# A change to a kernel

A Trainium2 kernel in Tile. Each change is traced through the code before it is run; then its result is given, and at the end why.

## The inputs

From the reference program:

~~~python
D_MODEL = 1024
BATCH = 1
SEQ = 256
DEPTH = 2
GRID_W = 64
CTX_LEN = 256
MIX = 256
N_BRANCH = 4
RET_HEADS = 4
RET_HEAD_DIM = MIX // RET_HEADS
CHUNK = 128
POOL_WINDOWS = (2, 4, 8, 16)
POOL_GROUP = MIX // len(POOL_WINDOWS)
FFT_GROUPS = 4
FFT_GROUP_DIM = MIX // FFT_GROUPS
D_FF = -(-8 * D_MODEL // (3 * 256)) * 256
IN_WIDTH = 9 * MIX + N_BRANCH * D_MODEL
ROPE_BASE = 10000.0
EPS = 1e-6
kernel_name = 'hybrid_retention_conv_fourier_pool_dit_block'
_drawn_inputs = setup_inputs
def setup_inputs(seed: int = 0) -> dict:
    key = jax.random.key(seed)
    ks = jax.random.split(key, 16)
    nrm = lambda k, shape, s: jax.random.normal(k, shape, jnp.float32) * s
    base_decay = jnp.asarray(np.log(2.0 ** (5 + np.arange(RET_HEADS)) - 1.0).astype(np.float32))
    return {
        'x': nrm(ks[0], (BATCH, SEQ, D_MODEL), 1.0),
        'c': nrm(ks[1], (BATCH, D_MODEL), 1.0),
        'ctx': nrm(ks[2], (BATCH, CTX_LEN, D_MODEL), 1.0),
        'c_ctx': nrm(ks[3], (D_MODEL,), 1.0),
        'w_mod': nrm(ks[4], (DEPTH, D_MODEL, 6 * D_MODEL), 0.5 * D_MODEL ** -0.5),
        'b_mod': nrm(ks[5], (DEPTH, 6 * D_MODEL), 0.02),
        'norm_g': 1.0 + nrm(ks[6], (DEPTH, 4, D_MODEL), 0.02),
        'w_in': nrm(ks[7], (DEPTH, D_MODEL, IN_WIDTH), D_MODEL ** -0.5),
        'ret_decay': base_decay[None, None, :] + nrm(ks[8], (DEPTH, 2, RET_HEADS), 0.1),
        'conv_w': nrm(ks[9], (DEPTH, 3, MIX), 3 ** -0.5),
        'pool_w': nrm(ks[10], (DEPTH, len(POOL_WINDOWS), POOL_GROUP, POOL_GROUP), POOL_GROUP ** -0.5),
        'pool_scale': 1.0 + nrm(ks[11], (DEPTH, MIX), 0.02),
        'w_branch': nrm(ks[12], (DEPTH, N_BRANCH, MIX, D_MODEL), MIX ** -0.5),
        'w_o': nrm(ks[13], (DEPTH, D_MODEL, D_MODEL), D_MODEL ** -0.5),
        'ffn_w_up': nrm(ks[14], (DEPTH, D_MODEL, 2 * D_FF), D_MODEL ** -0.5),
        'ffn_w_down': nrm(ks[15], (DEPTH, D_FF, D_MODEL), D_FF ** -0.5),
    }
def setup_inputs(seed=0):
    import zlib
    import numpy as np
    out = dict(_drawn_inputs(seed))
    spreads = {}
    factors = {}
    for name, (base, spread) in spreads.items():
        noise = np.random.default_rng([zlib.crc32(name.encode()), seed]).standard_normal(out[name].shape)
        drawn = base * np.exp(spread * noise) if base else spread * noise
        out[name] = __import__('jax').numpy.asarray(drawn.astype(out[name].dtype))
    for name, factor in factors.items():
        out[name] = (out[name] * factor).astype(out[name].dtype)
    return out
~~~

## The kernel

This version passes the check below. Parts that the changes do not touch are left out, as marked.

~~~python
from contextlib import ExitStack
from functools import partial
import concourse.bass as bass
import concourse.tile as tile
from concourse import mybir
from concourse._compat import with_exitstack
F32 = mybir.dt.float32
F32R = mybir.dt.float32r
BF16 = mybir.dt.bfloat16
AF = mybir.ActivationFunctionType
ALU = mybir.AluOpType
AX = mybir.AxisListType
PSUM = bass.MemoryType.PSUM
DRAM = bass.MemoryType.DRAM
P = 128
D = 1024
KC = D // P
SEQ = 256
MIX = 256
HEADS = 4
DH = 64
NBR = 4
DFF = 2816
NF = DFF // P
DEPTH = 2
EPS = 1e-6
LOG2E = 1.4426950408889634
VROW = 528
PIECE = 33
MOD_ORDER = (0, 2, 1, 3, 6, 8, 7, 9, 4, 5, 10, 11)
Q, K, V, G, BG, CG, XV, FU, PU, GATE = 0, 2, 4, 6, 8, 10, 12, 14, 16, 18
KEEP = 4
class Block:
    def __init__(self, src, name, n=1024, split=True):
        self.src, self.name, self.n, self.split = src, name, n, split
        self.raw = self.hi = self.lo = None
        self.done = False
class Step:
    def __init__(self, blocks, fn, free=None, tick=True):
        self.blocks, self.fn, self.tick = blocks, fn, tick
        self.free = blocks if free is None else free
class Weights:
    RAW, RING, AHEAD = 3, 4, 2
    def __init__(self, nc, raw, ring, blocks):
        self.nc, self.rawp, self.ring = nc, raw, ring
        self.blocks = blocks
        self.rung = [b for b in blocks if b.split]
        n = 0
        for i, b in enumerate(blocks):
            b.at, b.nth = i, n
            n += b.split
        self.loaded = self.cut = 0
        self.ahead, self.upto = self.AHEAD, 0
    def _load(self):
        b = self.blocks[self.loaded]
        old = self.blocks[self.loaded - self.RAW] if self.loaded >= self.RAW else None
        if old is not None and not (old.hi is not None if old.split else old.done):
            return False
        b.raw = self.rawp.tile([P, 1280], F32, tag="raw", name=f"raw_{b.name}")[:, : b.n]
        self.nc.sync.dma_start(b.raw, b.src)
        self.loaded += 1
        return True
    def _split(self):
        b = self.blocks[self.cut]
        if b.split:
            if b.nth >= self.RING and not self.rung[b.nth - self.RING].done:
                return False
            b.hi = self.ring.tile([P, 1280], F32R, tag="hi", name=f"hi_{b.name}")[:, : b.n]
            b.lo = self.ring.tile([P, 1280], F32R, tag="lo", name=f"lo_{b.name}")[:, : b.n]
            self.nc.scalar.activation(b.hi, b.raw, AF.Copy)
            self.nc.vector.tensor_tensor(b.lo, b.raw, b.hi.bitcast(F32), op=ALU.subtract)
        self.cut += 1
        return True
    def _due(self, upto):
        b = self.blocks[self.cut]
        return not b.split or b.nth <= self.blocks[upto].nth + self.ahead
    def pump(self, blocks):
        upto = self.upto = max([self.upto] + [b.at for b in blocks])
        more = True
        while more:
            more = False
            while self.loaded < len(self.blocks) and self._load():
                more = True
            while self.cut < self.loaded and self._due(upto) and self._split():
                more = True
        assert not blocks or self.cut > upto, (self.cut, upto)
@with_exitstack
def kernel_body(ctx: ExitStack, tc: tile.TileContext, a: dict, out: bass.AP):
    ctx.enter_context(tc.manual_schedule())
    nc = tc.nc
    def pool(name, bufs=1, stack=ctx, **kw):
        return stack.enter_context(tc.tile_pool(name=name, bufs=bufs, reuse_waits="tile", **kw))
    cst = pool("cst")
    dram = pool("scr", space=DRAM)
    sm = pool("sm", 4)
    md = pool("md")
    hp = pool("hp")
    rawp = pool("rawp", Weights.RAW)
    ring = pool("ring", Weights.RING)
    ps_a = pool("ps_a", 4, space=PSUM)
    ps_b = pool("ps_b", 3, space=PSUM)
    ps_m = pool("ps_m", 1, space=PSUM)
    banks = {"a": ps_a, "b": ps_b, "m": ps_m}
    def bank(tag, name, shape=None):
        t = banks[tag].tile([P, 512], F32, tag=tag, name=name)
        return t if shape is None else cut(t, shape)
    def cut(t, shape):
        n = 1
        for x in shape:
            n *= x
        t = t[:, :n]
        if len(shape) == 2:
            t = t.rearrange("p (a b) -> p a b", b=shape[1])
        if len(shape) == 3:
            t = t.rearrange("p (a b c) -> p a b c", b=shape[1], c=shape[2])
        return t
    def load(pl, shape, src, name, eng=None, **kw):
        t = pl.tile(shape, F32, name=name, **kw)
        (eng or nc.sync).dma_start(t, src)
        return t
    def split(hi, lo, src):
        nc.scalar.activation(hi, src, AF.Copy)
        nc.vector.tensor_tensor(lo, src, hi.bitcast(F32), op=ALU.subtract)
    def mm3(ps, st, mv, first, last):
        nc.tensor.matmul(ps, lhsT=st[0], rhs=mv[0], start=first, stop=False)
        nc.tensor.matmul(ps, lhsT=st[0], rhs=mv[1], start=False, stop=False)
        nc.tensor.matmul(ps, lhsT=st[1], rhs=mv[0], start=False, stop=last)
    sides = []
    def tick(n=2):
        for g in sides[:n]:
            sides.remove(g)
            if next(g, "end") != "end":
                sides.append(g)
# ... lines 134 to 137 left out
    mhalf = cst.tile([P, 4], F32, name="mhalf")
    nc.vector.memset(mhalf, -0.5)
    two = cst.tile([P, 2 * PIECE], F32, name="two")
    nc.vector.memset(two, 2.0)
    cs = cst.tile([P, KC, 32], F32, name="cs")
    nc.vector.memset(cs, 0.0)
    csig = cst.tile([P, 2, KC], F32, name="csig")
    nc.scalar.activation(csig, cin, AF.Sigmoid)
    nc.vector.tensor_tensor(cs[:, :, 0:2].rearrange("p k s -> p s k"), cin, csig, op=ALU.mult)
    bcol = load(cst, [P, DEPTH, 4, KC], a["b_col"], "bcol", nc.scalar)
    gcol = load(cst, [P, DEPTH, 2, KC], a["g_col"], "gcol", nc.scalar)
    chan = load(cst, [P, DEPTH, 2, 4], a["chan"], "chan", nc.scalar)
    bsel = load(cst, [P, 2], a["c_bsel"], "bsel", nc.scalar)
    rd = load(cst, [P, 18], a["ret"], "rd", nc.scalar)
    e12 = load(cst, [P, 2, 2 * PIECE], a["c_e12"], "e12", nc.scalar)
    kexp = load(cst, [P, 2, 2], a["c_kexp"], "kexp", nc.scalar)
    mods = {}
    gscr = dram.tile([DEPTH, P, 512], F32, name="gscr")
    def mod_mm(l, g, k, half, raw):
        if (l, g) not in mods:
            mods[l, g] = bank("m", f"modps{l}{g}")
        ps = mods[l, g]
        for j in range(2):
            q = 2 * half + j
            nc.tensor.matmul(
                ps[32 * q : 32 * q + 32, :],
                lhsT=cs[:, k, :],
                rhs=raw[:, j * 512 : (j + 1) * 512],
                start=(k == 0),
                stop=(k == KC - 1),
            )
    def mod_tiles(l, g):
        return [cst.tile([P, 2, KC], F32, name=f"{n}{l}{g}") for n in ("am", "sh")]
    def mod_cols(l, g, half, tiles, rows):
        pt = bank("b", f"modt{l}{g}{half}", [4, 64])
        hs = slice(64 * half, 64 * half + 64)
        for cb in range(4):
            nc.tensor.transpose(pt[:, cb, :], rows[hs, cb * P : (cb + 1) * P], ident[hs, hs])
        am, sh = tiles
        ks = slice(4 * half, 4 * half + 4)
        for s in range(2):
            b = [bcol[:, l, 2 * g + kind, ks] for kind in range(2)]
            nc.vector.tensor_tensor(sh[:, s, ks], pt[:, :, s], b[0], op=ALU.add)
            nc.vector.tensor_tensor(am[:, s, ks], pt[:, :, 32 + s], b[1], op=ALU.add)
            nc.vector.scalar_tensor_tensor(
                am[:, s, ks], am[:, s, ks], 1.0, gcol[:, l, g, ks], op0=ALU.add, op1=ALU.mult
            )
    def mod_end(l, g):
        if g < 2:
            rows = md.tile([P, 512], F32, tag="rows", name="modrows")
            nc.scalar.activation(rows, mods[l, g], AF.Copy)
            yield
            tiles = mod_tiles(l, g)
            for half in range(2):
                mod_cols(l, g, half, tiles, rows)
            mods[l, g] = tiles
        else:
            rows = load(md, [P, 512], a["b_row"][l], "brow", tag="rows")
            gain = load(md, [P, 512], a["g_row"][l], "gain", tag="gain")
            nc.vector.tensor_tensor(rows, mods[l, g], rows, op=ALU.add)
            nc.vector.tensor_tensor(rows, rows, gain, op=ALU.mult)
            nc.sync.dma_start(gscr[l], rows)
            yield
    def mod_steps(l, g):
        res = []
        for k in range(KC):
            bl = [Block(a["w_mod"][l, g, k, h], f"mod{l}{g}{k}{h}", split=False) for h in range(2)]
            def fn(k=k, bl=bl):
                for h in range(2):
                    mod_mm(l, g, k, h, bl[h].raw)
                if k == KC - 1:
                    sides.append(mod_end(l, g))
            res.append(Step(bl, fn, tick=False))
        return res
    def gate_row(pl, l, which, s):
        t = pl.tile([P, 2, 512], F32, tag="grow", name=f"grow{l}{which}{s}", bufs=2)
        row = gscr[l, 64 * which + s : 64 * which + s + 1, :]
        nc.sync.dma_start(t, bass.AP(row.tensor, row.offset, [[0, P], [32 * 512, 2], [1, 512]]))
        return t.rearrange("p a b -> p (a b)")
    vscr = [dram.tile([DEPTH * HEADS, VROW], F32, name=f"vscr{i}") for i in range(2)]
    kdec = cst.tile([P, DEPTH, 2, 2, HEADS], F32, name="kdec")
    def decays():
        n = 18
        t = lambda name: cst.tile([P, n], F32, name=name)
        neg, mag, e, den, s, s2, pol, lg = (t(x) for x in ("dneg", "dmag", "de", "dden", "ds", "ds2", "dpol", "dlg"))
        nc.vector.tensor_scalar(neg, rd, -1.0, None, op0=ALU.mult)
# ... lines 224 to 238 left out
        y = cst.tile([P, 2 * PIECE], F32, name="dy")
        nc.vector.tensor_scalar(y, e12[:, 0, :], lg[:, 0:1], None, op0=ALU.mult)
        nc.vector.scalar_tensor_tensor(y, e12[:, 1, :], lg[:, 1:2], y, op0=ALU.mult, op1=ALU.add)
        ky = cst.tile([P, DEPTH, 2, 2, HEADS], F32, name="dky")
        for l in range(DEPTH):
            for jt in range(2):
                for d in range(2):
# ... lines 246 to 249 left out
        v = cst.tile([P, 2 * PIECE], F32, name="dv")
# ... lines 251 to 260 left out
    def square(src, acc):
        junk = sm.tile([P, 512], BF16, tag="junk", name="junk", bufs=1)
        nc.scalar.activation(junk, src, AF.Square, scale=1.0 / 32.0, accum_out=acc)
    def rstd2(ss):
        ms = sm.tile([P, 1], F32, tag="ms", name="ms")
        nc.vector.tensor_scalar(ms, ss[:, 0:1], ss[:, 1:2], EPS, op0=ALU.add, op1=ALU.add)
        r = sm.tile([P, 1], F32, tag="rs", name="rs")
        nc.gpsimd.tensor_tensor(r, ms, mhalf[:, 0:1], op=ALU.pow)
        return r
    def pair(name):
        return sm.tile([P, 2], F32, tag="ss", name=name, bufs=6)
    halves = [slice(0, 512), slice(512, 1024)]
    def modulate(todo, s, am, sh, h):
        sl = slice(s * SEQ, (s + 1) * SEQ)
        fs = []
        for n, (k, src) in enumerate(todo):
            f = sm.tile([P, SEQ], F32, tag="hf", name="hf", bufs=4)
            sc, b = am[:, s, k : k + 1], sh[:, s, k : k + 1]
            if n % 4 == 1:
                nc.scalar.activation(f, src, AF.Identity, scale=sc, bias=b)
            else:
                nc.vector.tensor_scalar(f, src, sc, b, op0=ALU.mult, op1=ALU.add)
            fs.append(f)
        for (k, _), f in zip(todo, fs):
            split(h[0][k][:, sl], h[1][k][:, sl], f)
    def new_h(T, name):
        return [
            [hp.tile([P, T], F32R, tag=f"h{x}{k}", name=f"{name}{x}{k}") for k in range(KC)]
            for x in ("hi", "lo")
        ]
    xs = {}
    right = {}
    class Chain:
        def __init__(self, l, which, s, acc, ptag, hnext):
            self.l, self.which, self.s, self.acc, self.ptag, self.hnext = l, which, s, acc, ptag, hnext
            self.ts = (2 * s, 2 * s + 1)
            self.last = l == DEPTH - 1 and which == 1
            self.prod, self.rs, self.grow = {}, {}, None
        def load(self):
            self.grow = gate_row(right["g"], self.l, self.which, self.s)
        def one(self, t):
            acc = self.acc[t]
            self.prod[t] = right["g"].tile([P, 1024], F32, tag="big", name=f"prod{t}")
            ss = pair("ss")
            for n in range(2):
                square(acc[n], ss[:, n : n + 1])
                nc.vector.tensor_tensor(self.prod[t][:, halves[n]], acc[n], self.grow[:, halves[n]], op=ALU.mult)
            self.rs[t] = rstd2(ss)
# ... lines 309 to 321 left out
        def three(self, t):
            if not self.last:
                nc.vector.tensor_scalar(self.prod[t], xs[t], self.rs[t][:, 0:1], None, op0=ALU.mult)
        def turn(self, k0):
            l, which, s = self.l, self.which, self.s
            am, sh = mods[l, 1] if which == 0 else mods[l + 1, 0]
            todo = []
            for k in (k0, k0 + 1):
                pt = bank(self.ptag, f"xt{l}{which}{s}{k}")[:, :SEQ]
                for i, t in enumerate(self.ts):
                    nc.tensor.transpose(
                        pt[:, i * P : (i + 1) * P], self.prod[t][:, k * P : (k + 1) * P], ident
                    )
                todo.append((k, pt))
            modulate(todo, s, am, sh, self.hnext())
        def norms(self, ts):
            return [partial(f, t) for f in (self.one, self.two, self.three) for t in ts]
        def turns(self):
            return [partial(self.turn, k0) for k0 in range(0, KC, 2)]
    def staged(fns, wait=0):
        for _ in range(wait):
            yield
        for f in fns:
            f()
            yield
    ACC = {0: "aa", 1: "aa", 2: "bb", 3: "bm"}
    def doer(steps):
        def do(*fns):
            steps.append(Step([], lambda: [f() for f in fns], tick=False))
        return do
    def tail(steps, bl, fn, nt, chains, eager, before=None):
# ... lines 353 to 361 left out
        for ts in passes:
            for k in range(n, len(bl)):
                b = bl[k]
                for t in ts:
                    st = Step([b] if t == 0 else [], partial(fn, b, k, (t,)), tick=nt == 4)
                    st.free = [b] if t == nt - 1 else []
                    steps.append(st)
# ... lines 369 to 371 left out
            else:
                todo = c.norms(ts) + (c.turns() if ts[-1] % 2 else [])
                do(lambda todo=todo: sides.append(staged(todo)))
    def mixer(l, h, hnext, ctx_in=None):
        T = 512 if l == 0 else 256
        NS = T // SEQ
        NT = T // P
        ptag = ["b"]
        outer, early, late = ExitStack(), ExitStack(), ExitStack()
        P_ = {}
        steps = []
        def rt(tag, shape, name, bufs=1):
            n = 1
            for x in shape:
                n *= x
            return cut(P_["t"].tile([P, n], F32, tag=tag, name=name, bufs=bufs), shape)
        def ot(shape, name):
            return cut(P_["o"].tile([P, T + 32], F32, tag="o", name=name), shape)
        br, fix = [], {}
        vt = []
        do, at = doer(steps), partial
        def begin():
            bp = pool(f"br{l}", stack=outer)
            P_["m"] = pool(f"mg{l}", 2, stack=outer)
            P_["t"] = pool(f"rt{l}", stack=early)
            P_["o"] = pool(f"op{l}", 5 if l == 0 else 4, stack=early)
            for i in range(NBR):
                br.append([[bp.tile([P, T], F32R, name=f"br{l}{i}{c}{x}") for c in range(2)] for x in range(2)])
            t = P_["t"]
            vt.extend(rt(f"v{s}", [2, HEADS, DH], f"v{l}{s}") for s in range(2))
            fix["kt"] = rt("kt", [2, MIX], f"kt{l}")
            fix["pw"] = t.tile([P, 2, P], F32, name=f"pw{l}")
            nc.vector.memset(fix["pw"], 0.0)
        def fixed():
            t = P_["t"]
            fix["rope"] = load(t, [P, 2, SEQ], a["c_rope"], f"rope{l}")
            fix["inv"] = load(t, [P, 2, SEQ], a["c_inv"], f"inv{l}")
            fix["fcs"] = load(t, [P, 2 * P], a["c_fd"], f"fcs{l}")
            fix["fcn"] = load(t, [P, 2, 2, SEQ], a["c_fn"], f"fcn{l}")
            for c in range(2):
                for j in range(2):
                    b = slice(j * DH, (j + 1) * DH)
                    nc.sync.dma_start(fix["pw"][b, c, b], a["pool_w"][l, 2 * c + j])
        def proj(blk, name, ps=None, cols=slice(0, T)):
            if ps is None:
                ps = bank(ptag[0], name)[:, :T]
            for k in range(KC):
                sl = slice(k * P, (k + 1) * P)
                mm3(
                    ps[:, cols],
                    (blk.hi[:, sl], blk.lo[:, sl]),
                    (h[0][k][:, cols], h[1][k][:, cols]),
                    k == 0,
                    k == KC - 1,
                )
            return ps
        def center(ps, t):
            v3 = ps.rearrange("p (h d) -> p h d", d=DH)
            vm = sm.tile([P, HEADS], F32, tag="vm", name=f"vm{l}{t}")
            nc.vector.tensor_reduce(vm, v3, axis=AX.X, op=ALU.add)
            nc.vector.scalar_tensor_tensor(
                vt[t // 2][:, t % 2],
                vm.unsqueeze(2).to_broadcast([P, HEADS, DH]),
                -1.0 / DH,
                v3,
                op0=ALU.mult,
                op1=ALU.add,
            )
        def kv_ctx(blks):
            ps = [bank("b", f"kvps{t}") for t in range(2)]
            for k in range(KC):
                sl = slice((k % 2) * 512, (k % 2 + 1) * 512)
                w = blks[k // 2]
                for t in range(2):
                    ts = slice(SEQ + t * P, SEQ + (t + 1) * P)
                    mm3(ps[t], (h[0][k][:, ts], h[1][k][:, ts]), (w.hi[:, sl], w.lo[:, sl]), k == 0, k == KC - 1)
            for t in range(2):
                nc.scalar.activation(fix["kt"][:, t, :], ps[t][:, :MIX], AF.Copy)
                center(ps[t][:, MIX:], 2 + t)
            sides.append(both())
        def v_step(blks, s, tag=None):
            ps = bank(tag or ptag[0], f"vps{l}{s}", [2, MIX])
# ... lines 454 to 480 left out
        def g_step(blk, c):
            ps = proj(blk, f"gps{l}{c}")
            gs = rt("g", [T], f"g{l}{c}", 2)
            nc.scalar.activation(gs, ps, AF.Sigmoid)
            nc.vector.tensor_tensor(gs, gs, ps, op=ALU.mult)
            qk["g", c] = gs
            if c == 0 and l == 0:
                sides.append(both())
        def both():
            yield from retention(0)
            yield
            yield from retention(1)
        def vrow(i, hh, at, dims):
            row = vscr[i][l * HEADS + hh : l * HEADS + hh + 1, 0:1]
            return bass.AP(row.tensor, row.offset + at, dims)
        def retention(c):
# ... lines 497 to 561 left out
            def variance(s, ys):
                pv = bank("a", f"var{l}{c}{s}", [2, 2])
                for t in range(2):
                    nc.tensor.matmul(
                        pv[:, t, :], lhsT=ys[:, 0, t * P : (t + 1) * P], rhs=bsel, start=True, stop=True
                    )
                ms = sm.tile([P, 4], F32, tag="vms", name="vms")
                nc.vector.tensor_scalar(ms, pv.rearrange("p a b -> p (a b)"), EPS, None, op0=ALU.add)
                nc.gpsimd.tensor_tensor(ms, ms, mhalf, op=ALU.pow)
                rx = rt("rx", [4, DH], "rx", 2)
                nc.vector.tensor_copy(rx, ms.unsqueeze(2).to_broadcast([P, 4, DH]))
                return rx.rearrange("p a d -> p (a d)")
            def normed(s, ys, rx):
                pr = bank("a", f"yr{l}{c}{s}")[:, :SEQ]
                for t in range(2):
                    ts = slice(t * P, (t + 1) * P)
                    nc.tensor.matmul(pr[:, ts], lhsT=rx[:, ts], rhs=ident, start=True, stop=True)
                gy = ys[:, 1, :]
                nc.vector.tensor_tensor(gy, gy, pr, op=ALU.mult)
                sl = slice(s * SEQ, (s + 1) * SEQ)
                split(br[0][0][c][:, sl], br[0][1][c][:, sl], gy)
            yield
            am = {}
            for s in range(NS - 1, -1, -1):
                am[s] = scores(s)
                yield
# ... lines 588 to 593 left out
        def fourier(blk, c):
            ps = proj(blk, f"fu{l}{c}")
            u = ot([T], "fu")
            nc.scalar.activation(u, ps, AF.Copy)
            def rest():
                yield
                pf = []
                for s in range(NS):
                    pa = bank("a", f"fa{l}{c}{s}", [2, 2 * P])
                    for t in range(2):
                        lo = s * SEQ + t * P
                        nc.tensor.matmul(pa[:, t, :], lhsT=u[:, lo : lo + P], rhs=fix["fcs"], start=True, stop=True)
                    pf.append(ot([2, 2 * P], "pf") if NS == 2 else rt("pf", [2, 2 * P], "pf"))
                    nc.scalar.activation(pf[s], pa, AF.Copy)
                yield
                for s in range(NS):
                    pb = bank("a", f"fb{l}{c}{s}")[:, :SEQ]
                    for n in range(4):
                        t, j = n // 2, n % 2
                        nc.tensor.matmul(
                            pb,
                            lhsT=pf[s][:, t, j * P : (j + 1) * P],
                            rhs=fix["fcn"][:, t, j, :],
                            start=(n == 0),
                            stop=(n == 3),
                        )
                    sl = slice(s * SEQ, (s + 1) * SEQ)
                    split(br[2][0][c][:, sl], br[2][1][c][:, sl], pb)
            sides.append(rest())
        PW = SEQ + 16
        def pooling(blk, c):
            ps = proj(blk, f"pu{l}{c}")
            up = ot([NS, PW], "up")
            nc.vector.memset(up[:, :, 0:8], 0.0)
            nc.vector.memset(up[:, :, 8 + SEQ :], 0.0)
            nc.scalar.activation(up[:, :, 8 : 8 + SEQ], ps.rearrange("p (s n) -> p s n", n=SEQ), AF.Copy)
            s2 = ot([NS, PW], "s2")
            nc.vector.tensor_tensor(s2[:, :, 1:PW], up[:, :, 0 : PW - 1], up[:, :, 1:PW], op=ALU.add)
            z = ot([NS, SEQ], "z")
            at = lambda x, r, o: x[r, :, 8 + o : 8 + o + SEQ]
            lo_, hi_ = slice(0, DH), slice(DH, P)
            if c == 0:
                nc.vector.tensor_tensor(z[hi_], at(s2, hi_, -1), at(s2, hi_, 1), op=ALU.add)
                nc.vector.tensor_copy(z[lo_], at(s2, lo_, 0))
            else:
                s4 = ot([NS, PW], "s4")
                nc.vector.tensor_tensor(s4[:, :, 2 : PW - 1], s2[:, :, 1 : PW - 2], s2[:, :, 3:PW], op=ALU.add)
                nc.vector.tensor_tensor(z[lo_], at(s4, lo_, -2), at(s4, lo_, 2), op=ALU.add)
                nc.vector.tensor_tensor(
                    s2[hi_, :, 4 : PW - 3], s4[hi_, :, 2 : PW - 5], s4[hi_, :, 6 : PW - 1], op=ALU.add
                )
                nc.vector.tensor_tensor(z[hi_], at(s2, hi_, -4), at(s2, hi_, 4), op=ALU.add)
            nc.vector.tensor_tensor(
                z, z, fix["inv"][:, c : c + 1, :].to_broadcast([P, NS, SEQ]), op=ALU.mult
            )
            nc.vector.tensor_tensor(z, z, up[:, :, 8 : 8 + SEQ], op=ALU.subtract)
            def rest():
                yield
                pm = bank("a", f"pm{l}{c}")[:, :T]
                nc.tensor.matmul(
                    pm, lhsT=fix["pw"][:, c, :], rhs=z.rearrange("p s n -> p (s n)"), start=True, stop=True
                )
                f = rt("pmf", [T], "pmf")
                nc.scalar.activation(f, pm, AF.Copy, scale=chan[:, l, c, 3:4])
                split(br[3][0][c], br[3][1][c], f)
            sides.append(rest())
        r3 = lambda x: x.rearrange("p (s n) -> p s n", n=SEQ)
        cv = {}
        def conv_cg(blk, c):
            ps = proj(blk, f"cg{l}{c}")
            cv["c"] = ot([T], "cgs")
            nc.scalar.activation(cv["c"], ps, AF.Copy)
        def conv_xv(blk, c):
            ps = proj(blk, f"xv{l}{c}")
            u = ot([NS, SEQ + 2], "cu")
            nc.vector.memset(u[:, :, 0:1], 0.0)
            nc.vector.memset(u[:, :, SEQ + 1 :], 0.0)
            nc.vector.tensor_tensor(u[:, :, 1 : SEQ + 1], r3(ps), r3(cv["c"]), op=ALU.mult)
            w = ot([T], "cv")
            nc.scalar.activation(r3(w), u[:, :, 0:SEQ], AF.Copy, scale=chan[:, l, c, 0:1])
            for j in (1, 2):
# ... lines 675 to 678 left out
        def conv_bg(blk, c):
            ps = proj(blk, f"bg{l}{c}")
            w = cv["w"]
            nc.vector.tensor_tensor(w, w, ps, op=ALU.mult)
            split(br[1][0][c], br[1][1][c], w)
        def w_in(cb):
            return Block(a["w_in"][l, cb], f"in{l}{cb}")
        def add(fn, cb, *args):
            b = w_in(cb)
            steps.append(Step([b], lambda: fn(b, *args)))
        def add_many(fn, bl):
            steps.append(Step(bl, lambda: fn(bl)))
        def set_tag(t):
            ptag[0] = t
        def v_blocks():
            return [Block(a["w_v"][l, i], f"v{l}{i}") for i in range(2)]
        def qkg_steps(c):
            add(rotated, K + c, False, c)
            add(rotated, Q + c, True, c)
            add(g_step, G + c, c)
        def rest_steps():
            for c in range(2):
                add(fourier, FU + c, c)
                add(conv_cg, CG + c, c)
                add(conv_xv, XV + c, c)
                add(conv_bg, BG + c, c)
            for c in range(2):
                add(pooling, PU + c, c)
        steps.append(Step([], begin, tick=False))
        if l == 0:
            lat, ctx_ = slice(0, SEQ), slice(SEQ, T)
            vb, kb, qb = v_blocks(), w_in(K), w_in(Q)
            part = {}
            def first(b, n):
                part[n] = proj(b, f"{n}ps{l}0", ps=bank("b", f"{n}ps{l}0")[:, :T], cols=lat)
            do(lambda: ctx_in[0](partial(rt, "am", [512], bufs=3), partial(rt, "ys", [512], bufs=2)))
            steps.append(Step(vb, lambda: v_step(vb, 0), free=[]))
            do(ctx_in[1])
            steps.append(Step([kb], lambda: first(kb, "k"), free=[]))
            steps.append(Step([qb], lambda: first(qb, "q"), free=[]))
            do(ctx_in[2], fixed)
            steps.append(Step([], lambda: v_step(vb, 1, "a"), free=vb))
            steps.append(Step([], lambda: rotated(kb, False, 0, part["k"], ctx_), free=[kb]))
            steps.append(Step([], lambda: rotated(qb, True, 0, part["q"], ctx_), free=[qb]))
            add(g_step, G, 0)
            qkg_steps(1)
        else:
            do(lambda: set_tag("a"))
            add_many(lambda b: v_step(b, 0), v_blocks())
            do(fixed)
            qkg_steps(0)
            qkg_steps(1)
            do(drain_sides, lambda: set_tag("b"))
            add_many(kv_ctx, [Block(a["w_kv"][i], f"kv{i}") for i in range(4)])
        rest_steps()
        mg, merged = {}, {}
        acc = {}
        def gate(blk, m, i):
            ps = proj(blk, f"gate{l}{m}{i}")
            sg = P_["m"].tile([P, T], F32, tag="sg", name="sg", bufs=3)
            nc.scalar.activation(sg, ps, AF.Sigmoid)
            pb = bank("b", f"pb{l}{m}{i}")[:, :T]
            for c in range(2):
                sl = slice(1024 + c * P, 1024 + (c + 1) * P)
                mm3(pb, (blk.hi[:, sl], blk.lo[:, sl]), (br[i][0][c], br[i][1][c]), c == 0, c == 1)
            if m not in mg:
                mg[m] = P_["m"].tile([P, T], F32, tag="mg", name="mg")
                nc.vector.tensor_tensor(mg[m], sg, pb, op=ALU.mult)
            else:
                nc.vector.tensor_tensor(sg, sg, pb, op=ALU.mult)
                nc.vector.tensor_tensor(mg[m], mg[m], sg, op=ALU.add)
        def close_early():
            early.close()
            P_["l"] = pool(f"lt{l}", stack=late)
            if l == 0:
                xp = pool("xp", side="right")
                right["g"] = pool("gp", 2, side="right")
                for t in range(4):
                    src = a["x"] if t < 2 else a["ctx"]
                    xs[t] = load(xp, [P, D], src[(t % 2) * P : (t % 2 + 1) * P, :], f"xr{t}")
        def merge(m):
            parts = [P_["l"].tile([P, T], F32R, name=f"m{x}{l}{m}") for x in ("h", "l")]
            split(*parts, mg.pop(m))
            merged[m] = parts
        def wo(blk, m, ts):
            for t in ts:
                if t not in acc:
                    acc[t] = [bank(ACC[t][n], f"wo{l}{t}{n}") for n in range(2)]
                st = [x[:, t * P : (t + 1) * P] for x in merged[m]]
                for n in range(2):
                    mm3(acc[t][n], st, (blk.hi[:, halves[n]], blk.lo[:, halves[n]]), m == 0, m == KC - 1)
        chains = [Chain(l, 0, s, acc, "ab"[s] if NS == 2 else "b", hnext) for s in range(NS)]
        order = [(0, 1), (0, 2), (1, 1), (1, 2), (0, 3), (1, 3), (0, 0), (1, 0)]
        order += [(m, i) for m in range(2, KC) for i in (1, 2, 3, 0)]
        seen = {}
        for m, i in order:
            b = Block(a["w_gate"][l, m, i], f"gt{l}{m}{i}", 1280)
            steps.append(Step([b], lambda b=b, m=m, i=i: gate(b, m, i)))
            seen[m] = seen.get(m, 0) + 1
            if seen[m] == NBR:
# ... lines 779 to 784 left out
        def close():
            late.close()
            outer.close()
        return steps, close, chains
    def ffn(l, h, hnext, before, chains):
        T = 512 if l == 0 else 256
        NS = T // SEQ
        outer, early, late = ExitStack(), ExitStack(), ExitStack()
        P_ = {}
        sh_, sl_, sc_ = [], [], []
        steps = []
        do, at = doer(steps), partial
        def begin():
            P_["s"] = pool(f"s{l}", stack=outer)
            P_["t"] = pool(f"ft{l}", 2, stack=early)
        pps = {}
        def up_mm(blk, b, cols, tag):
            if b not in pps:
                pps[b] = bank(tag, f"up{l}{b}")[:, :T]
            for k in range(KC):
                sl = slice(k * P, (k + 1) * P)
                mm3(
                    pps[b][:, cols],
                    (blk.hi[:, sl], blk.lo[:, sl]),
                    (h[0][k][:, cols], h[1][k][:, cols]),
                    k == 0,
                    k == KC - 1,
                )
        sgs = {}
        def up_a(f):
            sg = P_["t"].tile([P, T], F32, tag="sg", name="fsg")
            nc.scalar.activation(sg, pps[f], AF.Sigmoid)
            nc.vector.tensor_tensor(sg, sg, pps[f], op=ALU.mult)
            sgs[f] = sg
        def up_u(f):
            sg, u = sgs.pop(f), pps[NF + f]
            sf = P_["t"].tile([P, SEQ], F32, tag="sf", name="sf")
            nc.vector.tensor_tensor(sf, sg[:, :SEQ], u[:, :SEQ], op=ALU.mult)
            if NS == 2:
                sc = P_["s"].tile([P, SEQ], F32, name=f"sc{f}")
                nc.vector.tensor_tensor(sc, sg[:, SEQ:], u[:, SEQ:], op=ALU.mult)
                sc_.append(sc)
            hi = P_["s"].tile([P, SEQ], F32R, name=f"shi{f}")
            lo = P_["s"].tile([P, SEQ], F32R, name=f"slo{f}")
# ... lines 829 to 831 left out
        def up_block(b):
            return Block(a["w_up"][l, b], f"up{l}{b}")
# ... lines 834 to 845 left out
                def fn(f=f, b=b, blk=blk):
                    up_mm(blk, b, ctx_, None)
                    (up_a if b == f else up_u)(f)
# ... lines 849 to 856 left out
                def fn(f=f, b=b, blk=blk):
                    up_mm(blk, b, slice(0, T), "b")
                    (up_a if b == f else up_u)(f)
                steps.append(Step([blk], fn))
        acc, csplit = {}, {}
        def ctx_split(k):
            hi = P_["c"].tile([P, SEQ], F32R, tag="chi", name="chi")
            lo = P_["c"].tile([P, SEQ], F32R, tag="clo", name="clo")
            split(hi, lo, sc_[k])
            csplit[k] = (hi, lo)
        def down(blk, k, ts):
            for t in ts:
                if t not in acc:
                    acc[t] = [bank(ACC[t][n], f"dn{l}{t}{n}") for n in range(2)]
                if t == 2 and k not in csplit:
                    ctx_split(k)
                part = (sh_[k], sl_[k]) if t < 2 else csplit[k]
                st = [x[:, (t % 2) * P : (t % 2 + 1) * P] for x in part]
                for n in range(2):
                    mm3(acc[t][n], st, (blk.hi[:, halves[n]], blk.lo[:, halves[n]]), k == 0, k == NF - 1)
        def mid():
            early.close()
            P_["c"] = pool(f"fc{l}", KEEP, stack=late)
        ends = [Chain(l, 1, s, acc, "ab"[s], hnext) for s in range(NS)]
        do(*[c.load for c in ends])
        if NS == 2:
            do(mid)
        bl = [Block(a["w_down"][l, k], f"dn{l}{k}") for k in range(NF)]
        tail(steps, bl, down, T // P, ends, [] if l == 0 else [(0,), (1,)], ctx_split if NS == 2 else None)
        def close():
            late.close()
            early.close()
            outer.close()
        return steps, close
    def drain_sides():
        while sides:
            tick()
    def weave(steps, extra, first, last):
        res, extra, n, put = [], list(extra), 0, 0
        total = len(extra)
        for st in steps:
            res.append(st)
            if st.blocks and st.tick:
                n += 1
                while extra and put < total * (n - first) / (last - first):
                    res.append(extra.pop(0))
                    put += 1
        assert not extra
        return res
    h = {}
    def get_h(key, T):
        def fn():
            if key not in h:
                h[key] = new_h(T, f"h{key}")
            return h[key]
        return fn
    first = [
        [Block(a["w_mod"][0, 0, k, half], f"mod00{k}{half}", split=False) for k in range(KC)] for half in range(2)
    ]
    h0 = get_h(0, 512)()
    xn, xt = {}, {}
    def x_load(t, tiles):
        src = a["x"] if t < 2 else a["ctx"]
        xn[t] = tiles
        for n in range(2):
            nc.sync.dma_start(tiles[n], src[(t % 2) * P : (t % 2 + 1) * P, halves[n]])
    def x_norm(ts):
        r = {}
        for t in ts:
            ss = pair("ss0")
            for n in range(2):
                square(xn[t][n], ss[:, n : n + 1])
            r[t] = rstd2(ss)
        for t in ts:
            for n in range(2):
                nc.vector.tensor_scalar(xn[t][n], xn[t][n], r[t][:, 0:1], None, op0=ALU.mult)
    def x_turn(s, k):
        pt = bank("a", f"x0t{s}{k}")[:, :SEQ]
        for i, t in enumerate((2 * s, 2 * s + 1)):
            src = xn[t][k // 4][:, (k % 4) * P : (k % 4 + 1) * P]
            nc.tensor.transpose(pt[:, i * P : (i + 1) * P], src, ident)
        return pt
    def lat_turn():
        for k in range(KC):
            xt[k] = x0.tile([P, SEQ], F32, name=f"x0s{k}")
            nc.vector.tensor_copy(xt[k], x_turn(0, k))
    steps = []
    tiles = mod_tiles(0, 0)
    def mod_first(half, k):
        mod_mm(0, 0, k, half, first[half][k].raw)
        if k == KC - 1:
            hs = slice(64 * half, 64 * half + 64)
            rows = md.tile([P, 512], F32, tag=("rows", "gain")[half], name="modrows")
            nc.scalar.activation(rows[hs], mods[0, 0][hs], AF.Copy)
            mod_cols(0, 0, half, tiles, rows)
    def lat_hidden(half):
        modulate([(k, xt[k]) for k in range(4 * half, 4 * half + 4)], 0, *tiles, h0)
    def ctx_load(*rt):
        for t in (2, 3):
            x_load(t, [rt[t - 2](name=f"x{t}{n}") for n in range(2)])
    def ctx_norm():
        x_norm((2, 3))
        next(decay)
        sides.append(decay)
    def ctx_hidden():
        for k in range(0, KC, 2):
            modulate([(k, x_turn(1, k)), (k + 1, x_turn(1, k + 1))], 1, *tiles, h0)
    decay = decays()
    plan = {
        (0, 0): [lambda: x_norm((0, 1))],
        (0, 2): [lambda: next(decay)],
        (0, 3): [lat_turn, lambda: next(decay)],
        (1, 0): [lambda: lat_hidden(0)],
    }
    for t in range(2):
        both = x0.tile([P, D], F32, name=f"x{t}")
        x_load(t, [both[:, half] for half in halves])
    for half in range(2):
        for k in range(KC):
            def fn(half=half, k=k):
                mod_first(half, k)
                for f in plan.get((half, k), []):
                    f()
            steps.append(Step([first[half][k]], fn, tick=False))
    def cut_to(n):
        weights.ahead = n
        weights.pump([])
    def started():
        cut_to(0)
        lat_hidden(1)
        cut_to(Weights.AHEAD)
        start.close()
    steps.append(Step([], started, tick=False))
    mix0, end0, ch0 = mixer(0, h0, get_h("m0", 512), (ctx_load, ctx_norm, ctx_hidden))
    steps += weave(mix0, mod_steps(0, 1) + mod_steps(0, 2) + mod_steps(1, 0), 6, 46)
    ff0_h = get_h("m0", 512)
    parts = {}
    class Later:
        def __init__(self, key):
            self.key = key
        def __getitem__(self, i):
            return h[self.key][i]
    ff0, end1 = ffn(0, Later("m0"), get_h("f0", 512), end0, ch0)
    steps += weave(ff0, mod_steps(1, 1) + mod_steps(1, 2), 5, 42)
    mix1, end2, ch1 = mixer(1, Later("f0"), get_h("m1", 256))
    mix1.insert(0, Step([], end1, tick=False))
    steps += mix1
    ff1, end3 = ffn(1, Later("m1"), None, end2, ch1)
    steps += ff1
    blocks, had = [], set()
    for st in steps:
        for b in st.blocks:
            if id(b) not in had:
                had.add(id(b))
                blocks.append(b)
    weights = Weights(nc, rawp, ring, blocks)
    weights.ahead = -1
    for st in steps:
        weights.pump(st.blocks)
        st.fn()
        for b in st.free:
            b.done = True
        if st.tick:
            tick()
    drain_sides()
    end3()
def _layouts(v):
    import numpy as np
    c = np.ascontiguousarray
    d = {"x": c(v["x"][0]), "ctx": c(v["ctx"][0])}
    d["c_in"] = c(np.stack([v["c"][0].reshape(KC, P).T, v["c_ctx"].reshape(KC, P).T], 1))
    wm = v["w_mod"].reshape(DEPTH, KC, P, 12, 512)[:, :, :, list(MOD_ORDER)]
    wm = wm.reshape(DEPTH, KC, P, 3, 2, 2, 512).transpose(0, 3, 1, 4, 2, 5, 6)
    d["w_mod"] = c(wm).reshape(DEPTH, 3, KC, 2, P, 1024)
    b = v["b_mod"].reshape(DEPTH, 6, KC, P)[:, [0, 1, 3, 4]]
    d["b_col"] = c(b.transpose(3, 0, 1, 2))
    d["g_col"] = c(v["norm_g"][:, [0, 2]].reshape(DEPTH, 2, KC, P).transpose(3, 0, 1, 2))
    rows = v["b_mod"].reshape(DEPTH, 12, 512)[:, [4, 5, 10, 11]]
    d["b_row"] = c(np.repeat(rows, 32, axis=1))
    rows = v["norm_g"][:, [1, 3]].reshape(DEPTH, 4, 512)
    d["g_row"] = c(np.repeat(rows, 32, axis=1))
    wi = v["w_in"].reshape(DEPTH, KC, P, 50, P).transpose(0, 3, 2, 1, 4)
    d["w_in"] = c(wi).reshape(DEPTH, 50, P, 1024)
    wv = v["w_in"][:, :, 512:768].reshape(DEPTH, 2, 4, P, MIX).transpose(0, 1, 3, 2, 4)
    d["w_v"] = c(wv).reshape(DEPTH, 2, P, 1024)
    wk = v["w_in"][1][:, 256:768].reshape(4, 2, P, 512).transpose(0, 2, 1, 3)
    d["w_kv"] = c(wk).reshape(4, P, 1024)
    wg = d["w_in"][:, GATE:].reshape(DEPTH, NBR, KC, P, 1024).transpose(0, 2, 1, 3, 4)
    wb = v["w_branch"].reshape(DEPTH, NBR, 2, P, KC, P).transpose(0, 4, 1, 3, 2, 5)
    d["w_gate"] = np.concatenate([wg, wb.reshape(DEPTH, KC, NBR, P, 2 * P)], 4)
    d["w_in"] = c(d["w_in"][:, :GATE])
    d["w_o"] = c(v["w_o"]).reshape(DEPTH, KC, P, D)
    wu = v["ffn_w_up"].reshape(DEPTH, KC, P, 2 * NF, P).transpose(0, 3, 2, 1, 4)
    d["w_up"] = c(wu).reshape(DEPTH, 2 * NF, P, 1024)
    d["w_down"] = c(v["ffn_w_down"]).reshape(DEPTH, NF, P, D)
    chan = np.concatenate([v["conv_w"], v["pool_scale"][:, None]], 1)
    d["chan"] = c(chan.reshape(DEPTH, 4, 2, P).transpose(3, 0, 2, 1))
    d["pool_w"] = c(v["pool_w"])
    r = v["ret_decay"]
    byrow = np.repeat(r.transpose(0, 2, 1).reshape(DEPTH * HEADS, 2), 16, axis=0)
    d["ret"] = c(np.concatenate([byrow, np.repeat(r.reshape(1, 16), P, axis=0)], 1))
    return d
def _constants():
# ... lines 1060 to 1064 left out
    e = (p[:, None] % 16) * PIECE + np.arange(PIECE) - 256
    e = np.concatenate([e, -e], 1)
    d["c_e12"] = np.stack([np.maximum(e, 0), np.maximum(-e, 0)], 1).astype(f4)
    j = p[:, None] + P * np.arange(2)
# ... lines 1069 to 1086 left out
    inv = np.zeros((P, 2, SEQ))
# ... lines 1088 to 1092 left out
def kernel(**inputs):
# ... lines 1094 to 1099 left out
    for name, x in feed.items():
        arrays[f"in_{name}"] = x
        args[name] = nc.dram_tensor(f"in_{name}", x.shape, mybir.dt.from_np(x.dtype), kind="ExternalInput").ap()
    out = nc.dram_tensor("out_0", (SEQ, D), F32, kind="ExternalOutput").ap()
# ... lines 1104 to 1108 left out
~~~

## The check

Each version is built for the chip and then run in the instruction-level simulator with its race detector on. The run must end, and the outputs must be finite and agree with the reference within bounds. A version can fail by a data race, a semaphore race, a deadlock, NaN or inf, wrong values, a read of memory that it has not written, or a refusal by the build. The simulator fills memory that was never written with NaN and refuses most reads of bytes that still belong to an earlier tile. Tile gives a tile its slot at its first write; tiles of one tag take their slots in the order in which the code first writes them, while other ready work may be reordered; a deadlock over slots is found when the kernel is built.

## Change 1, to the kernel above

~~~diff
--- before.py
+++ after.py
@@ -31,8 +31,9 @@
 Q, K, V, G, BG, CG, XV, FU, PU, GATE = 0, 2, 4, 6, 8, 10, 12, 14, 16, 18
 KEEP = 4
 class Block:
-    def __init__(self, src, name, n=1024, split=True):
+    def __init__(self, src, name, n=1024, split=True, tag=None):
         self.src, self.name, self.n, self.split = src, name, n, split
+        self.tag = tag or ("raw" if split else "mraw")
         self.raw = self.hi = self.lo = None
         self.done = False
 class Step:
@@ -40,7 +41,7 @@
         self.blocks, self.fn, self.tick = blocks, fn, tick
         self.free = blocks if free is None else free
 class Weights:
-    RAW, RING, AHEAD = 3, 4, 2
+    RAW, RING, AHEAD = 2, 4, 2
     def __init__(self, nc, raw, ring, blocks):
         self.nc, self.rawp, self.ring = nc, raw, ring
         self.blocks = blocks
@@ -50,13 +51,17 @@
             b.at, b.nth = i, n
             n += b.split
         self.loaded = self.cut = 0
+        self.prior = {"raw": [], "mraw": []}
         self.ahead, self.upto = self.AHEAD, 0
     def _load(self):
         b = self.blocks[self.loaded]
-        old = self.blocks[self.loaded - self.RAW] if self.loaded >= self.RAW else None
+        prior = self.prior[b.tag]
+        old = prior[-self.RAW] if len(prior) >= self.RAW else None
         if old is not None and not (old.hi is not None if old.split else old.done):
             return False
-        b.raw = self.rawp.tile([P, 1280], F32, tag="raw", name=f"raw_{b.name}")[:, : b.n]
+        n = 1280 if b.tag == "raw" else 1024
+        b.raw = self.rawp.tile([P, n], F32, tag=b.tag, name=f"raw_{b.name}")[:, : b.n]
+        prior.append(b)
         self.nc.sync.dma_start(b.raw, b.src)
         self.loaded += 1
         return True
@@ -182,7 +187,7 @@
             nc.vector.scalar_tensor_tensor(
                 am[:, s, ks], am[:, s, ks], 1.0, gcol[:, l, g, ks], op0=ALU.add, op1=ALU.mult
             )
-    def mod_end(l, g):
+    def mod_end(l, g, const):
         if g < 2:
             rows = md.tile([P, 512], F32, tag="rows", name="modrows")
             nc.scalar.activation(rows, mods[l, g], AF.Copy)
@@ -192,10 +197,9 @@
                 mod_cols(l, g, half, tiles, rows)
             mods[l, g] = tiles
         else:
-            rows = load(md, [P, 512], a["b_row"][l], "brow", tag="rows")
-            gain = load(md, [P, 512], a["g_row"][l], "gain", tag="gain")
-            nc.vector.tensor_tensor(rows, mods[l, g], rows, op=ALU.add)
-            nc.vector.tensor_tensor(rows, rows, gain, op=ALU.mult)
+            rows = md.tile([P, 512], F32, tag="rows", name="grows")
+            nc.vector.tensor_tensor(rows, mods[l, g], const.raw[:, :512], op=ALU.add)
+            nc.vector.tensor_tensor(rows, rows, const.raw[:, 512:], op=ALU.mult)
             nc.sync.dma_start(gscr[l], rows)
             yield
     def mod_steps(l, g):
@@ -205,9 +209,12 @@
             def fn(k=k, bl=bl):
                 for h in range(2):
                     mod_mm(l, g, k, h, bl[h].raw)
-                if k == KC - 1:
-                    sides.append(mod_end(l, g))
+                if k == KC - 1 and g < 2:
+                    sides.append(mod_end(l, g, None))
             res.append(Step(bl, fn, tick=False))
+        if g == 2:
+            const = Block(a["mod_row"][l], f"modrow{l}", split=False)
+            res.append(Step([const], lambda: list(mod_end(l, g, const)), tick=False))
         return res
     def gate_row(pl, l, which, s):
         t = pl.tile([P, 2, 512], F32, tag="grow", name=f"grow{l}{which}{s}", bufs=2)
@@ -274,7 +281,7 @@
         sl = slice(s * SEQ, (s + 1) * SEQ)
         fs = []
         for n, (k, src) in enumerate(todo):
-            f = sm.tile([P, SEQ], F32, tag="hf", name="hf", bufs=4)
+            f = sm.tile([P, SEQ], F32, tag="hf", name="hf", bufs=3)
             sc, b = am[:, s, k : k + 1], sh[:, s, k : k + 1]
             if n % 4 == 1:
                 nc.scalar.activation(f, src, AF.Identity, scale=sc, bias=b)
@@ -405,7 +412,6 @@
         def fixed():
             t = P_["t"]
             fix["rope"] = load(t, [P, 2, SEQ], a["c_rope"], f"rope{l}")
-            fix["inv"] = load(t, [P, 2, SEQ], a["c_inv"], f"inv{l}")
             fix["fcs"] = load(t, [P, 2 * P], a["c_fd"], f"fcs{l}")
             fix["fcn"] = load(t, [P, 2, 2, SEQ], a["c_fn"], f"fcn{l}")
             for c in range(2):
@@ -622,6 +628,7 @@
             sides.append(rest())
         PW = SEQ + 16
         def pooling(blk, c):
+            inv = load(P_["t"], [P, 1, SEQ], a["c_inv"][:, c : c + 1], f"inv{l}{c}", tag="inv")
             ps = proj(blk, f"pu{l}{c}")
             up = ot([NS, PW], "up")
             nc.vector.memset(up[:, :, 0:8], 0.0)
@@ -643,9 +650,7 @@
                     s2[hi_, :, 4 : PW - 3], s4[hi_, :, 2 : PW - 5], s4[hi_, :, 6 : PW - 1], op=ALU.add
                 )
                 nc.vector.tensor_tensor(z[hi_], at(s2, hi_, -4), at(s2, hi_, 4), op=ALU.add)
-            nc.vector.tensor_tensor(
-                z, z, fix["inv"][:, c : c + 1, :].to_broadcast([P, NS, SEQ]), op=ALU.mult
-            )
+            nc.vector.tensor_tensor(z, z, inv.to_broadcast([P, NS, SEQ]), op=ALU.mult)
             nc.vector.tensor_tensor(z, z, up[:, :, 8 : 8 + SEQ], op=ALU.subtract)
             def rest():
                 yield
@@ -653,7 +658,7 @@
                 nc.tensor.matmul(
                     pm, lhsT=fix["pw"][:, c, :], rhs=z.rearrange("p s n -> p (s n)"), start=True, stop=True
                 )
-                f = rt("pmf", [T], "pmf")
+                f = ot([T], "pmf")
                 nc.scalar.activation(f, pm, AF.Copy, scale=chan[:, l, c, 3:4])
                 split(br[3][0][c], br[3][1][c], f)
             sides.append(rest())
@@ -735,7 +740,7 @@
         acc = {}
         def gate(blk, m, i):
             ps = proj(blk, f"gate{l}{m}{i}")
-            sg = P_["m"].tile([P, T], F32, tag="sg", name="sg", bufs=3)
+            sg = P_["m"].tile([P, T], F32, tag="sg", name="sg", bufs=2)
             nc.scalar.activation(sg, ps, AF.Sigmoid)
             pb = bank("b", f"pb{l}{m}{i}")[:, :T]
             for c in range(2):
@@ -911,7 +916,7 @@
             return h[key]
         return fn
     first = [
-        [Block(a["w_mod"][0, 0, k, half], f"mod00{k}{half}", split=False) for k in range(KC)] for half in range(2)
+        [Block(a["w_mod"][0, 0, k, half], f"mod00{k}{half}", split=False, tag=("raw", "mraw")[k % 2]) for k in range(KC)] for half in range(2)
     ]
     h0 = get_h(0, 512)()
     xn, xt = {}, {}
@@ -946,11 +951,12 @@
         mod_mm(0, 0, k, half, first[half][k].raw)
         if k == KC - 1:
             hs = slice(64 * half, 64 * half + 64)
-            rows = md.tile([P, 512], F32, tag=("rows", "gain")[half], name="modrows")
+            rows = md.tile([P, 512], F32, tag="rows", name="modrows")
             nc.scalar.activation(rows[hs], mods[0, 0][hs], AF.Copy)
             mod_cols(0, 0, half, tiles, rows)
     def lat_hidden(half):
-        modulate([(k, xt[k]) for k in range(4 * half, 4 * half + 4)], 0, *tiles, h0)
+        for k in (4 * half, 4 * half + 2):
+            modulate([(k, xt[k]), (k + 1, xt[k + 1])], 0, *tiles, h0)
     def ctx_load(*rt):
         for t in (2, 3):
             x_load(t, [rt[t - 2](name=f"x{t}{n}") for n in range(2)])
@@ -1031,10 +1037,8 @@
     b = v["b_mod"].reshape(DEPTH, 6, KC, P)[:, [0, 1, 3, 4]]
     d["b_col"] = c(b.transpose(3, 0, 1, 2))
     d["g_col"] = c(v["norm_g"][:, [0, 2]].reshape(DEPTH, 2, KC, P).transpose(3, 0, 1, 2))
-    rows = v["b_mod"].reshape(DEPTH, 12, 512)[:, [4, 5, 10, 11]]
-    d["b_row"] = c(np.repeat(rows, 32, axis=1))
-    rows = v["norm_g"][:, [1, 3]].reshape(DEPTH, 4, 512)
-    d["g_row"] = c(np.repeat(rows, 32, axis=1))
+    rows = [v["b_mod"].reshape(DEPTH, 12, 512)[:, [4, 5, 10, 11]], v["norm_g"][:, [1, 3]].reshape(DEPTH, 4, 512)]
+    d["mod_row"] = np.repeat(np.concatenate(rows, 2), 32, axis=1)
     wi = v["w_in"].reshape(DEPTH, KC, P, 50, P).transpose(0, 3, 2, 1, 4)
     d["w_in"] = c(wi).reshape(DEPTH, 50, P, 1024)
     wv = v["w_in"][:, :, 512:768].reshape(DEPTH, 2, 4, P, MIX).transpose(0, 1, 3, 2, 4)
~~~

### Trace

1. The hunks, in order.
 - `Block` gains `tag`, and `RAW` goes 3→2.
 - `_load` keeps one history per tag. "raw" has width 1280, "mraw" 1024, two slots each.
 - `mod_end` takes `const`. For g=2 it reads `const.raw` and runs inside its own step.
 - `mod_steps(l,2)` returns nine steps instead of eight.
 - `hf` goes 4→3 buffers. `fix["inv"]` becomes a one-buffer tag "inv" loaded in `pooling`.
 - `pmf` moves to tag "o". `sg` goes 3→2.
 - The first 16 blocks alternate tags, and `modrows` uses "rows" for both halves.
 - `lat_hidden` works in pairs. `b_row` and `g_row` become `mod_row`.

2. Can `_load` hand out a slot too early? With two slots, `prior[-2]` is the previous owner. A split block is released once `hi` exists, a non-split block once done. First 16 blocks: raw k0, mraw k0+1, raw, mraw load; the fifth needs block 0 `done`, set after its step. A middle mod pair needs the two mraw blocks of the step before, which are done. Around const the order is m0, m1, const, n0, n1: n1 needs const done, and the const step precedes. Any block that stalls the in-order load belongs to an earlier step, so `assert self.cut > upto` holds. Four kv blocks: all are due, and each is cut before the load two later. Closed.

3. Space common to the whole kernel: rawp was 3·1280·4 = 15360 bytes and is now 2·5120 + 2·4096 = 18432, so +3072. `hf` gives back 1024 and tag "gain" 2048: net zero. The mixer pools shrink: inv by 1024, pmf by up to 2048, sg by up to 2048. No growth.

4. Is `mod_row` right? (2,4,512) joined with (2,4,512) on axis 2 gives (2,4,1024); repeated by 32 it is (2,128,1024). Columns 0:512 hold the bias and 512: the gain, as `const.raw` is sliced. The pump loads const before the step. The add has one PSUM input, which VectorE may read; the second op is SBUF only. `free` marks const done only after the list has run. Correct.

5. Small buffers. `modulate` writes every f before any split, so three buffers need todo ≤ 3. All calls (`turn`, `ctx_hidden`, `lat_hidden`) now pass two. `sg` lives inside one gate. The half-0 `rows` are read by `mod_cols` before the half-1 write. `inv` for c=1 waits for the z multiply of c=0, whose weights are earlier on the sync queue, so no cycle arises.

6. Tag "o" with pmf: can f for c=0 find no slot? In layer 0 there are five: z0, up1, s2, s4 and z1 are live in the second pooling. The c=0 matmul then releases z0 before f is written. In layer 1, with four, z1 takes z0's slot after that matmul, and f takes one that DVE frees in pooling c=1. Neither wait points back at f. Width T+32 covers T. Closed.

7. The weave. Mixer 0 now receives 8+9+8 = 25 extras over `first=6, last=46`; before it was 24. Does this move group boundaries relative to `tick`? Bank "m" has one buffer, and `mod_end(0,1)` reads it from `sides`. Extra i goes in when i < 25(n−6)/40. i=7 (k=7 of group 1): n−6 > 11.2, so n=18. i=8 (k=0 of group 2): n−6 > 12.8, so n=19. Before, i=8 needed n−6 > 13.33, so n=20. Two ticks lay between; now there is one, that of step 19.

8. What runs in that tick? Counted steps: vb 1, kb 2, qb 3, G0 4, K1 Q1 G1 5–7, fourier/conv 8–15, pooling 16 and 17, gates from 18. `both()` (B) enters at 4. Assume B still alive and the decays finished.
 - Tick 16: [B,P0], both advance.
 - Step 17 adds P1: [B,P0,P1]. The tick runs B and P0 (P0 ends), leaving [P1,B].
 - Tick 18: P1 yields, B advances: [P1,B].
 - The k=7 step appends M = mod_end(0,1): [P1,B,M].
 - Tick 19 takes `sides[:2]` = P1 and B. M does not run.
 
 The group 2 k=0 step follows at once, while M's `nc.scalar.activation(rows, mods[l, g], AF.Copy)` is issued only in tick 20.

9. Is B alive at tick 18? From tick 4 it has had 15 resumptions by then. Printed yields: one at the start, two after `scores`, per retention, plus one between the two. The remaining yields of `retention` are left out. The gate order puts branch 0 last, at n=24, which suggests retention runs well past step 18. Two yields per sequence around `variance` and `normed` would make 7+1+7 = 15 yields, so B would still take a turn in tick 19. Likely, not proved.

10. Consequence if so. The first matmul of modps02 needs the single "m" slot, still owned by modps01 until M's copy. PE holds that matmul ahead of gate step 20's `proj`. ACT has that gate's `Sigmoid`, which reads that `proj`, ahead of M's copy. The Trainium skill states that ScalarE is strict FIFO and that matmuls start in program order. PE waits for ACT and ACT for PE: a cycle, under `manual_schedule`, unless the copy is hoisted.

11. Other boundaries. Group 2 to (1,0) in mixer 0: const at n=32, next at 34, and mod_end now runs inline, safe. In `ffn` 17 extras over 37: i=7 at n=21, i=8 at n=23, still two ticks. The changed spacing bites only in mixer 0.

12. Weighing: slot history, space, layouts and small buffers close. The one open place is bank "m" between groups (0,1) and (0,2), where the ninth step removes one tick and `mod_end` is third in line. Forecast: a slot deadlock found at build; a pass remains possible if retention ends earlier than its place in the gate order suggests.

Verdict before the run: it deadlocks (chance of passing: 36 in 100).

### Result

The version deadlocked.

~~~text
DeadlockException: Deadlock detected!
Tile raw_mod0210_1682 (needed by I-1683, InstDMACopy from kernel.py::65) is waiting for a slot of tag 'mraw' of pool 'rawp' (bufs=2); all of that tag's slots are held by raw_mod0200_1607, raw_mod0201_1609.
Tile modps02_1677 (needed by I-1678, InstMatmult from kernel.py::167) is waiting for a slot of tag 'm' of pool 'ps_m' (bufs=1); all of that tag's slots are held by modps01_949.
If the tiles on a line above must be live at the same time, raise bufs= for their tag or give some of them another tag.
  line 1108, in kernel: with tile.TileContext(nc) as tc:
~~~

## Trying a fix

Step 10 found it: modps02 waits for tag 'm' (bufs=1), held by modps01_949, whose ACT copy sits third in `sides`. The wait of raw_mod0210 for 'mraw' follows from it. Issuing that copy inside the k=7 step releases the bank in every group, independent of tick spacing.

~~~diff
--- before.py
+++ after.py
@@ -211,5 +211,7 @@
                     mod_mm(l, g, k, h, bl[h].raw)
                 if k == KC - 1 and g < 2:
-                    sides.append(mod_end(l, g, None))
+                    end = mod_end(l, g, None)
+                    next(end)
+                    sides.append(end)
             res.append(Step(bl, fn, tick=False))
         if g == 2:
~~~

`next(end)` issues the copy to its first `yield`, so modps01 is free before modps02 is written; `mod_cols` still runs from a tick. The single `rows` slot is now held from the k=7 step, but its next writer, the const step of group 2, comes many ticks later. No tile or byte is added. Left-out lines and a fault hidden behind the build stop, such as in pmf's move to tag "o", remain the risk. Chance of passing: 84 in 100.

The patched version passed the check.

The run confirms that with the copy issued in the k=7 step the build orders every instruction and the check passes; the patched version was not run on a chip. The patch cures the fault and keeps every part of the change. It gives up a little freedom: the copy enters the scalar queue before the work of the next ticks. The same line serves every group with `g < 2` that `mod_steps` builds; `mod_first` and the `const` step already issue their reads of the bank inside a step, so no other reader of a `modps` tile needs mending.

## Why change 1 failed

The deciding rule is that a slot is freed only when the last access to its tile has finished, here a read, and a reader that stands in an in-order queue behind work that waits for that slot, directly or through another queue, cannot free it. It comes from the code and the message. Before the change, 24 extras left two ticks between the last matmul of `modps01` and the first of `modps02`, enough to reach `mod_end`. Nothing in the code tied the copy to the next group; only that spacing did.

On a chip. The build stops while the instructions are being ordered, so no program exists and nothing reaches a chip.

The trace in hindsight. The forecast was right. Steps 7 and 8 decided it: 8 < 25(n−6)/40 first holds at n=19, against n=20 with 24 extras, and, if `both()` is still alive, `sides[:2]` then takes pooling's `rest` and `both()`. Step 9 rested on left-out yields of `retention` and guessed two per sequence; step 8 also assumed the decays had finished. The result agrees that `mod_end` was not reached in time but does not count those yields. The pass of the patched version agrees with steps 3, 6 and 11, which found nothing else in the way.

To carry over. When a change adds a step to a list spread by a ratio such as `weave`, find each queued generator that holds the last reader of a tile whose slot is needed again. Recount the ticks from the append of that generator to the first write that needs the slot, and compare them with its place among the generators that a tick advances. Issuing the reader in the step itself, ahead of that write, removes the dependence on the count.
